# A change to a kernel

A Trainium2 kernel in raw Bass. Each change is traced through the code before it is run; then its result is given, and at the end why.

## The inputs

From the reference program:

~~~python
D_MODEL = 2048
BATCH = 1
SEQ = 128
DEPTH = 2
DEC_BATCH = 1
DEC_SEQ = 256
PAST_LEN = 128
GRID_W = 64
EXPAND = 2
E_MIX = EXPAND * D_MODEL
E_A = E_MIX // 2
E_B = E_MIX - E_A
HEAD_DIM = 128
N_HEADS_A = E_A // HEAD_DIM
NA_ROWS = 8
NA_COLS = 16
NA_QB = 16
NA_KS = NA_QB + NA_COLS
SHORT_CONV = 3
E_C = E_MIX
CONF_CONV = 31
N_EVEN = (DEPTH + 1) // 2
N_ODD = DEPTH // 2
ALPHA = (2.0 * DEPTH) ** 0.25
BETA = (8.0 * DEPTH) ** -0.25
LN_EPS = 1e-5
NEG_BIG = -1e30
kernel_name = "hybrid_natten_shortconv_conformer_dit_step"
_drawn_inputs = setup_inputs
def setup_inputs(seed: int = 0) -> dict:
    key = jax.random.key(seed)
    ks = jax.random.split(key, 24)
    f32 = jnp.float32
    nrm = lambda k, s: jax.random.normal(k, s, f32)
    return {
        "x_prompt": nrm(ks[0], (BATCH, SEQ, D_MODEL)),
        "x_sample": nrm(ks[1], (DEC_BATCH, DEC_SEQ, D_MODEL)),
        "cache_k": nrm(ks[2], (DEC_BATCH, N_EVEN, PAST_LEN, N_HEADS_A, HEAD_DIM)),
        "cache_v": nrm(ks[3], (DEC_BATCH, N_EVEN, PAST_LEN, N_HEADS_A, HEAD_DIM)),
        "c": nrm(ks[4], (DEC_BATCH, D_MODEL)),
        "c_ctx": nrm(ks[5], (D_MODEL,)),
        "w_ada": nrm(ks[6], (DEPTH, D_MODEL, 3 * D_MODEL)) * D_MODEL ** -0.5,
        "b_ada": nrm(ks[7], (DEPTH, 3 * D_MODEL)) * 0.01,
        "ln_g": 1.0 + 0.01 * nrm(ks[8], (DEPTH, D_MODEL)),
        "ln_b": 0.01 * nrm(ks[9], (DEPTH, D_MODEL)),
        "w_in_even": nrm(ks[10], (N_EVEN, D_MODEL, 4 * E_A + 4 * E_B)) * D_MODEL ** -0.5,
        "conv_short_w": nrm(ks[11], (N_EVEN, SHORT_CONV, E_B)) * SHORT_CONV ** -0.5,
        "rpb": 0.02 * nrm(ks[12], (N_EVEN, N_HEADS_A, 2 * NA_ROWS - 1, 2 * NA_COLS - 1)),
        "w_out_even": nrm(ks[13], (N_EVEN, E_MIX, D_MODEL)) * (E_MIX ** -0.5) * BETA,
        "w_in_odd": nrm(ks[14], (N_ODD, D_MODEL, 3 * E_C)) * D_MODEL ** -0.5,
        "conv_conf_w": nrm(ks[15], (N_ODD, CONF_CONV, E_C)) * CONF_CONV ** -0.5,
        "conv_conf_b": 0.01 * nrm(ks[16], (N_ODD, E_C)),
        "ln_conf_g": 1.0 + 0.01 * nrm(ks[17], (N_ODD, E_C)),
        "ln_conf_b": 0.01 * nrm(ks[18], (N_ODD, E_C)),
        "w_out_odd": nrm(ks[19], (N_ODD, E_C, D_MODEL)) * (E_C ** -0.5) * BETA,
    }
def setup_inputs(seed=0):
    import zlib
    import numpy as np
    out = dict(_drawn_inputs(seed))
    spreads = {}
    factors = {'cache_k': 4.48,
     'cache_v': 4.059,
     'b_ada': 5.251,
     'ln_g': 12.908,
     'ln_b': 12.911,
     'rpb': 200.0,
     'conv_conf_b': 23.292,
     'ln_conf_g': 200.0,
     'ln_conf_b': 200.0}
    for name, (base, spread) in spreads.items():
        noise = np.random.default_rng([zlib.crc32(name.encode()), seed]).standard_normal(out[name].shape)
        drawn = base * np.exp(spread * noise) if base else spread * noise
        out[name] = __import__('jax').numpy.asarray(drawn.astype(out[name].dtype))
    for name, factor in factors.items():
        out[name] = (out[name] * factor).astype(out[name].dtype)
    return out
~~~

## The kernel

This version passes the check below. Parts that the changes do not touch are left out, as marked.

~~~python
from contextlib import ExitStack
import concourse.bass as bass
from concourse import mybir
ALU = mybir.AluOpType
ACT = mybir.ActivationFunctionType
AX_X = mybir.AxisListType.X
F32 = mybir.dt.float32
F32R = mybir.dt.float32r
ds = bass.ds
P = 128
D = 2048
KD = D // P
TC, TL = 128, 256
T = TC + TL
E_MIX = 4096
KE = E_MIX // P
HEADS = 16
GRID_W = 64
ROWS = TL // GRID_W
NA_ROWS, NA_COLS = 8, 16
N_DR = 2 * ROWS - 1
SKEW_W = 2 * GRID_W
RPB_R, RPB_C = 2 * NA_ROWS - 1, 2 * NA_COLS - 1
# ... lines 24 to 28 left out
SLAB_K = 8
RING = 4
# ... lines 31 to 38 left out
class Phase:
    def __init__(self, before, bodies, order, first=0):
        self.bodies, self.order = bodies, order
# ... lines 42 to 44 left out
        self.nraw, self.nw, self.na = len(order), len(self.weights), len(self.maps)
# ... lines 46 to 59 left out
    def w(self, i, k):
        return self.w0 + k + i * self.nw
    def a(self, i, k):
        return self.a0 + k + i * self.na
# ... lines 64 to 68 left out
    def low(self, i, k):
        return k % 2, self.w0 // 2 + k // 2 + i * (self.nw // 2) + 1 + RING // 2
# ... lines 71 to 75 left out
CHUNK = 4 * P
PARTS = 8
# ... lines 78 to 89 left out
AHEAD = 6
FIRST_PAIRS = [[(0, 0), (1, 0)], [(2, 0), (3, 0)], [(4, 0), (5, 0)], [(0, 1), (1, 1)], [(2, 1), (3, 1)], [(4, 1), (5, 1)]]
FIRST_PAIRS += PAIRS[6:]
FIRST = Phase(None, 1, [("w", s, q) for pair in FIRST_PAIRS for s, q in pair])
FIRST_SLOTS = list(range(AHEAD)) * 2 + list(range(RING))
EVEN = Phase(FIRST, HEADS, _order, first=1)
# ... lines 96 to 100 left out
OUT_SLABS = [("w", s, q) for q in range(4) for s in range(4)]
# ... lines 102 to 105 left out
OUT0 = Phase(EVEN, 4, _order + OUT_SLABS[12:])
WITH_GATE = (1, 2, 4, 5, 7)
ODD_STRIPS, _order = [], []
def _strips(names, parts):
    first = len(ODD_STRIPS)
# ... lines 111 to 118 stand in the diff
    if _c > 1 and _c % 8 in WITH_GATE:
        _order += _strips([("g", _gate)], [(0, 0), (0, 1)])
        _gate += 1
# ... lines 122 to 126 left out
ODD = Phase(OUT0, 1, _order)
# ... lines 128 to 130 left out
NORM_FROM = ODD_TAIL // 2 + 5
# ... lines 132 to 137 left out
V_, K_, Q_, GA_, CG_, XIN_, BG_, GB_ = range(8)
ADDED = {}
for _t in range(KD):
    _body, _pair = (1, 3 + _t) if _t < 4 else (_t // 4 + 1, 1 + _t % 4) if _t < KD - 4 else (3, 6 + (_t > KD - 4))
    ADDED.setdefault((_body, _pair), []).append(_t)
POOLED = KD - 1
CALLS = (POOLED, KE - 2, POOLED)
BEFORE = (0, KD, KD + KE)
CLEARED = (1, 2 + POOLED, 3 + POOLED + KE - 2)
# ... lines 147 to 153 stand in the diff
        self.base, self.k, self.i, self.per = 0, 0, 0, 0
    def enter(self, i, per):
        self.base += self.k
        self.i, self.per, self.k = i, per, 0
    def leave(self, bodies):
# ... lines 159 to 164 left out
def program(nc, xT, w_ada, w_in_even, w_out_even, w_in_odd, w_out_odd, params, conf_w, rpb,
            cache_k, cache_v, mask, ident, yT, new_k, new_v):
    ctx = ExitStack()
    with ctx:
        sb = lambda name, shape, dt=F32: nc.alloc_sbuf_tensor(name, [P] + shape, dt)
        sem = lambda name: ctx.enter_context(nc.semaphore(name))
# ... lines 171 to 173 left out
        def placed(name, shape, dt, offset):
            return nc.alloc_sbuf_tensor_at(name, [P] + shape, dt, offset=offset)
        x = sb("x", [KD, T])
        at, _ = arena("input_or_high", KE * T * 4)
        h_hi = placed("h_hi", [KD, T], F32R, at)
        h_lo = placed("h_lo", [KD, T], F32R, at + KD * T * 4)
        o_hi = placed("o_hi", [KE, T], F32R, at)
        at, _ = arena("mixed", KE * T * 4)
# ... lines 182 to 186 left out
        w_hi = [sb(f"w_hi{s}", [SLAB_K, P], F32R) for s in range(RING)]
        w_lo = [sb(f"w_lo{s}", [SLAB_K, P], F32R) for s in range(RING)]
        beyond = at + MAP_RING * 8 * CHUNK
        w_hi.append(None)
# ... lines 191 to 196 stand in the diff
        mod_next = sb("mod_next", [2, KD, 2])
        eyes = sb("eye", [P + 2])
        eye, pick = eyes[:, 0:P], eyes[:, P:P + 2]
        ones = sb("ones", [P])
        at, _ = arena("blocks", 4 * T * 4)
# ... lines 202 to 205 left out
        at, _ = arena("sums", 4 * T * 4)
        assert at == below + 2 * T * 4
        w_hi[RING] = placed("w_hi_sums", [SLAB_K, P], F32R, below)
        w_lo[RING] = placed("w_lo_sums", [SLAB_K, P], F32R, below + SLAB_K * P * 4)
        total = placed("total", [T], F32, at)
        rstd = placed("rstd", [T], F32, at + T * 4)
# ... lines 212 to 217 stand in the diff
            nonlocal at
            n = 4
            for k in shape:
                n *= k
            t = placed(name, shape, F32, at)
# ... lines 223 to 236 left out
        at = base
        cw = scratch("cw", [KE, TAPS])
        PADW = T + 3 * HALO
        up = [scratch(f"up{e}", [PADW]) for e in range(2)]
# ... lines 241 to 244 left out
        at = base
        rows = scratch("rows", [2, CHUNK])
        bank = [nc.alloc_psum_tensor(f"bank{b}", [P, 512], F32) for b in range(8)]
        STRIP = bank[0:4]
        B_V, B_S0, B_S1, B_MISC = 4, 5, 6, 7
# ... lines 250 to 252 left out
        skew = nc.dram_tensor("skew", (HEADS, N_DR, GRID_W, SKEW_W), F32, kind="Internal").ap()
        gates = nc.dram_tensor("gates", (KE, P, T), F32, kind="Internal").ap()
# ... lines 255 to 261 stand in the diff
            a, b = PARAMS[name]
            return par[:, a:b]
        raw_landed = [sem(f"raw_landed{s}") for s in range(RING)]
        slots_found = sem("slots_found")
        map_landed = [sem(f"map_landed{m}") for m in range(MAP_RING)]
        map_used = sem("map_used")
        hi_ready = sem("hi_ready")
        lo_ready = [sem("lo_ready_even"), sem("lo_ready_odd")]
        slab_used = sem("slab_used")
        ada_used = sem("ada_used")
        bank_free = [sem(f"bank_free{s}") for s in range(RING)]
        x_landed = [sem(f"x_landed{j}") for j in range(GROUPS)]
        eye_landed, params_landed = sem("eye_landed"), sem("params_landed")
        cond_cleared = sem("cond_cleared")
        conf_w_landed = sem("conf_w_landed")
        cond_ready = sem("cond_ready")
        rows_out, turned, mod_ready = sem("rows_out"), sem("turned"), sem("mod_ready")
        gates_stored, gates_landed = [sem(f"gates_stored{e}") for e in range(2)], [sem(f"gates_landed{e}") for e in range(4)]
        consts_ready = sem("consts_ready")
        dve_step = sem("dve_step")
# ... lines 282 to 287 stand in the diff
        head_done = sem("head_done")
        skewed, bias_landed, cache_landed, bias_ready = (
            sem(n) for n in ("skewed", "bias_landed", "cache_landed", "bias_ready"))
        affine_done = sem("affine_done")
        kv_stored, kt_free, y_stored = sem("kv_stored"), sem("kt_free"), sem("y_stored")
        osplit_top, osplit_ready = sem("osplit_top"), sem("osplit_ready")
        z_added, z_ready, x_scaled, total_ready = (sem(n) for n in ("z_added", "z_ready", "x_scaled", "total_ready"))
        pool_centered = sem("pool_centered")
        mean_done, centered, squared, square_used, scaled, x_ready = (
            sem(n) for n in ("mean_done", "centered", "squared", "square_used", "scaled", "x_ready"))
        u_ready, pivot_ready, pivot_applied, energy_ready = (
            sem(n) for n in ("u_ready", "pivot_ready", "pivot_applied", "energy_ready"))
        mean_taken, mean_known, context_ready = sem("mean_taken"), sem("mean_known"), sem("context_ready")
        inv_var_ready, rstd_ready = sem("inv_var_ready"), sem("rstd_ready")
        sums_ready, mean_col_ready, mean_spread, rstd_spread = (
            sem(n) for n in ("sums_ready", "mean_col_ready", "mean_spread", "rstd_spread"))
        un_ready, us_ready, mixed_ready = (sem(n) for n in ("un_ready", "us_ready", "mixed_ready"))
# ... lines 305 to 307 left out
        def low_half(eng, ph, i, k):
            slot, _ = ph.raw(i, "w", k)
            mine = slot_of(ph, k)
            eng.wait_ge(hi_ready, ph.w(i, k) + 1)
            eng.tensor_tensor(w_lo[mine][:], raw[slot][:], w_hi[mine][:].bitcast(F32), ALU.subtract)\
               .then_inc(lo_ready[k % 2], 1)
        block = ctx.enter_context(nc.Block())
        @block.sync
        def _(sp):
# ... lines 317 to 321 left out
            def load(ph, i, r, src):
                slot = (ph.raw0 + r) % RING
                kind, k = ph.previous(r)
                if kind == "w":
                    odd, value = ph.low(i, k)
# ... lines 327 to 382 left out
        def _(pe):
# ... lines 384 to 386 left out
            def slab(ph, i, k, hi, lo, blocks_ready=None, t0=0, t1=SLAB_K):
                s, q = ph.weights[k]
                b, value = ph.bank(i, s)
                out = (strip_of(ph, s) if ph is FIRST else STRIP[b])[:, 0:T]
                slot = slot_of(ph, k)
                odd, ready = ph.low(i, k)
                if t0 == 0:
                    if q == 0 and not (ph is FIRST and s in (CG_, XIN_)):
                        pe.wait_ge(bank_free[b], value)
                    pe.wait_ge(lo_ready[odd], ready)
                for t in range(t0, t1):
                    kk = q * SLAB_K + t
                    last = q == ph.parts - 1 and t == SLAB_K - 1
                    if blocks_ready:
                        pe.wait_ge(blocks_ready[0], blocks_ready[1] + kk + 1)
                    pe.matmul(out, w_hi[slot][:, t, :], hi[:, kk, :], start=(kk == 0), stop=False)
                    pe.matmul(out, w_hi[slot][:, t, :], lo[:, kk, :], start=False, stop=False)
                    mm = pe.matmul(out, w_lo[slot][:, t, :], hi[:, kk, :], start=False, stop=last)
                if t1 == SLAB_K:
                    mm.then_inc(slab_used, 1)
# ... lines 407 to 443 left out
            for k in range(AHEAD, 2 * AHEAD):
                ahead(k, 6, SLAB_K)
# ... lines 446 to 455 stand in the diff
                for n in range(8):
                    ins = pe.transpose(bank[(B_V, B_MISC)[n // 4]][:, n % 4 * P:(n % 4 + 1) * P],
                                       part_late[:, n % 2, n // 2 * P:(n // 2 + 1) * P], eye)
                ins.then_inc(part_turned, 1)
            def even_head(i, first):
# ... lines 461 to 474 left out
                for j in range(3):
                    ins = pe.transpose(bank[B_V][:, j * P:(j + 1) * P], vT[:, j * P:(j + 1) * P], eye)
                ins.then_inc(att_T, 1)
                if first:
                    slab(FIRST, 0, 2 * BG_, h_hi, h_lo, None, SLAB_K // 2, SLAB_K)
# ... lines 480 to 491 stand in the diff
                    pe.matmul(bank[b][:, TL:TL + P], q_tile, kcT[:], start=True, stop=True)
                pe.matmul(bank[B_MISC][:, 0:P], qT[:, 0:TC], kT[:, 0:TC], start=True, stop=True).then_inc(att_S, 1)
                for k in range(2 * BG_ + first, 2 * BG_ + 3):
                    slab(EVEN, i, k, h_hi, h_lo)
# ... lines 496 to 501 left out
                pe.transpose(bank[B_S1][:, 2 * P:3 * P], prob[:, 6 * P:7 * P], eye).then_inc(att_PT, 1)
# ... lines 503 to 567 left out
            for t in range(HIGH_FIRST):
                pe.wait_ge(top_ready, KD + t + 1)
                for k in range(3):
                    if not t:
                        odd, ready = ODD.low(0, k)
# ... lines 573 to 593 left out
        def _(act):
            act.sem_inc(slab_used, RING)
            def split_high(ph, i, pair):
                for k in (2 * pair, 2 * pair + 1):
                    high_half(ph, i, k)
            def high_half(ph, i, k):
# ... lines 600 to 606 stand in the diff
                act.activation(w_hi[mine][:], raw[slot][:], ACT.Copy).then_inc(hi_ready, 1)
            act.wait_ge(params_landed, 16)
            act.wait_ge(cond_cleared, 1)
            act.activation(cond[:, :, 0:2], par_of("cond").rearrange("p (t c) -> p t c", c=2),
                           ACT.Silu).then_inc(cond_ready, 1)
            for t in range(KD):
                act.wait_ge(full_ready, t + 1)
                act.activation(h_hi[:, t, :], full[t % 2][:], ACT.Copy).then_inc(top_ready, 1)
                for k in {3: range(0, 6), 7: range(6, 9), 11: range(9, 12)}.get(t, ()):
                    high_half(FIRST, 0, k)
            def last_gate(i):
                act.wait_ge(slab_used, EVEN.used(i, GB_))
                act.activation(sgb[:], STRIP[GB_ % RING][:, 0:T], ACT.Silu).then_inc(bank_free[GB_ % RING], 1)
            def even_head(i, first):
                ph = FIRST if first else EVEN
                def strip_out(s, to, func):
                    act.wait_ge(slab_used, ph.used(i, s))
                    act.activation(to, strip_of(ph, s)[:, 0:T], func).then_inc(bank_free[s % RING], 1)
# ... lines 625 to 640 left out
                if not first:
                    split_high(EVEN, i, 5)
                strip_out(CG_, o[:, ds(i + HEADS, 1), :], ACT.Copy)
                if first:
                    split_high(FIRST, 0, 7)
                act.wait_ge(att_T, i + 1)
# ... lines 647 to 653 stand in the diff
                    p = prob[:, a * P:b * P]
                    act.activation(p, p, ACT.Exp, bias=stat[:, 0, n:n + 1],
                                   accum_out=stat[:, 1, n:n + 1]).then_inc(exp_ready, 1)
                act.wait_ge(recip_ready, i + 1)
                for n, (a, b) in enumerate(((0, 3), (3, 6), (6, 7))):
# ... lines 659 to 665 left out
                act.activation(probT[:, 4:7, :], bank[B_S1][:, 0:3 * P].rearrange("p (a b) -> p a b", a=3),
                               ACT.Copy).then_inc(pt_ready, 1)
# ... lines 668 to 670 left out
            act.wait_ge(slab_used, TOP_FREE)
            act.wait_ge(head_done, HEADS // 2 + 1)
# ... lines 673 to 675 left out
            for k in range(4, SLAB_K):
                act.activation(o_hi[:, k, :], o[:, k, :], ACT.Copy).then_inc(osplit_top, 1)
            def out_projection(ph, layer):
                def advance(n):
                    k = n - 2
                    if SLAB_K <= k < KE:
                        if k == SLAB_K:
                            act.wait_ge(head_done, HEADS + 1)
                            act.wait_ge(slab_used, ph.w0 + RING)
                        act.activation(o_hi[:, k, :], o[:, k, :], ACT.Copy).then_inc(osplit_top, 1)
                def body(i, first, last):
                    for pair in range(8):
# ... lines 688 to 690 left out
                        if not (last and pair == 7):
                            split_high(ph, i, pair + 1)
                        if first and layer:
                            odd_step(PAIRS_ODD + pair)
                        elif first:
                            for n in STEPS_OF.get(pair, ()):
# ... lines 697 to 704 stand in the diff
                    body(i, i == 0, bool(layer) and i == ph.bodies - 1)
            def square_of(call, t, src, ready, count):
                act.wait_ge(ready, count + t + 1)
# ... lines 708 to 710 left out
            def root(call, to, inverse):
                act.wait_ge(inv_var_ready, call + 1)
                act.activation(to, inverse, ACT.Sqrt).then_inc(rstd_ready, 1)
            def affine(layer, t):
                g, b = (par_of(n)[:, layer * KD + t:layer * KD + t + 1] for n in ("ln_g", "ln_b"))
# ... lines 716 to 730 stand in the diff
                act.wait_ge(slab_used, ODD.used(0, s))
                act.wait_ge(gates_stored[c % 2], 16 * (c // 2 + 1))
                b, _ = ODD.bank(0, s)
                act.activation(sg[c % 2][:], STRIP[b][:, 0:T], ACT.Silu).then_inc(bank_free[b], 1)
                evicted(act, ODD, 0, s)
                act.dma_start(gates[c], sg[c % 2][:]).then_inc(gates_stored[c % 2], 16)
            def sigmoid_out(s, c):
                act.wait_ge(slab_used, ODD.used(0, s))
# ... lines 739 to 747 left out
            def odd_step(n):
                for k in SPLIT.get(n, ()):
                    act.wait_ge(mixed_ready, k + 1)
                    if k == 0:
                        act.wait_ge(slab_used, ODD.w(0, ODD.nw - 5) + 1 + RING)
                    if k == KD // 2:
                        act.wait_ge(slab_used, OUT1.w0 + RING)
                    act.activation(o_hi[:, k, :], o[:, k, :], ACT.Copy).then_inc(osplit_top, 1)
# ... lines 756 to 761 left out
            for n in range(PAIRS_ODD):
                for s, (kind, c) in odd_ready(n):
                    if kind == "g":
# ... lines 765 to 771 stand in the diff
                for s, (kind, c) in odd_ready(n):
                    if kind == "b" and c == 3:
# ... lines 774 to 793 left out
        def _(dve):
            steps = Steps()
            def step(ins):
                ins.then_inc(dve_step, 1)
                dve.wait_ge(dve_step, steps.passed())
# ... lines 799 to 838 left out
            def finish(j):
                dve.wait_ge(turned, 2 * j + 2)
                for a in range(2):
# ... lines 842 to 844 left out
                    ins = dve.scalar_tensor_tensor(mod[:, a, 4 * j:4 * j + 4, :], got, float(a), bb, ALU.add, ALU.add)
# ... lines 846 to 854 left out
            mod_flat = mod[:].rearrange("p s t c -> p (s t c)")
            def even_head(i, first):
# ... lines 857 to 859 left out
                def map_ahead():
# ... lines 861 to 863 left out
                    for t in range(2):
                        for c in range(2):
                            w, by = raw_flat[slot][:, t * CHUNK:(t + 1) * CHUNK], cond[:, 2 * k + t, c:c + 1]
                            to = part[:, c, :]
                            if k == t == 0:
                                ins = dve.tensor_scalar(to, w, by, None, ALU.mult)
                            else:
                                ins = dve.scalar_tensor_tensor(to, w, by, to, ALU.mult, ALU.add)
                            if 2 * t + c < 3:
                                alternate(ins, starts=(k == 0 and t == 0 and c == 0))
                    ins.then_inc(ada_used, 1)
                    dve.wait_ge(ada_used, EVEN.a(i, k) + 1 + RING)
                def strip_ahead(n):
                    for h in range(2):
# ... lines 878 to 883 stand in the diff
                        for k in {1: (4, 5), 2: (6, 7), 3: (10, 11)}.get(j, ()):
                            low_half(dve, FIRST, 0, k)
# ... lines 886 to 899 left out
                dve.wait_ge(slab_used, (FIRST if first else EVEN).used(i, XIN_))
                evicted(dve, EVEN, i, CG_)
                dve.tensor_tensor(cx[:, 1:1 + TC], xin[:, 0:TC], mix[:, 0:TC], ALU.mult)
                ins = dve.tensor_tensor(cx[:, 2 + TC:2 + T], xin[:, TC:T], mix[:, TC:T], ALU.mult)
# ... lines 904 to 906 left out
                for tap in range(3):
                    wt = par_of("short_w")[:, ds(i + tap * KD, 1)]
                    for a, b, z in ((0, TC, 0), (TC, T, 1)):
# ... lines 910 to 912 left out
                        else:
                            ins = dve.scalar_tensor_tensor(dst, src, wt, dst, ALU.mult, ALU.add)
# ... lines 915 to 925 left out
                dve.tensor_scalar(stat[:, 0, :], stat[:, 2, :], -1.0, None, ALU.mult).then_inc(max_ready, 1)
                dve.wait_ge(exp_ready, 3 * i + 3)
                dve.reciprocal(stat[:, 3, :], stat[:, 1, :]).then_inc(recip_ready, 1)
                dve.wait_ge(slab_used, EVEN.used(i, BG_))
                ins = dve.tensor_tensor(mix, mix, STRIP[BG_ % RING][:, 0:T], ALU.mult)
# ... lines 931 to 933 left out
            def head_out(i):
                mix = o[:, ds(i + HEADS, 1), :].rearrange("p a b -> p (a b)")
                evicted(dve, EVEN, i, GB_)
                step(dve.tensor_tensor(mix, mix, sgb[:], ALU.mult))
                head = o[:, ds(i, 1), :].rearrange("p a b -> p (a b)")
# ... lines 939 to 950 stand in the diff
                even_head(i, False)
            steps.leave(EVEN.bodies - 1)
# ... lines 953 to 959 left out
            dve.wait_ge(head_done, HEADS + 1)
            ada_bias((2, 5))
            def odd_step(n):
                def scale(k):
                    dve.wait_ge(mean_taken, k + 1)
                    dve.tensor_tensor(o[:, k, :], o[:, k, :], rstd_bank, ALU.mult).then_inc(un_ready, 1)
# ... lines 966 to 973 left out
            def out_projection(ph, layer):
# ... lines 975 to 978 left out
                def body(i, first, last):
                    for pair in range(8):
# ... lines 981 to 991 left out
                        if i == 0 and pair == 5:
                            for t in range(4):
                                if layer:
                                    dve.wait_ge(x_ready, t + 1)
# ... lines 996 to 1001 stand in the diff
                            for t in range(4):
                                dve.wait_ge(z_added, 4 * layer + t + 1)
                                dve.tensor_tensor(x[:, t, :], x[:, t, :], bank[B_S0][:, 0:T], ALU.subtract)\
                                   .then_inc(z_ready, 1)
                        if i == 1 and pair in (3, 4, 5):
                            for t in range(4 * pair - 8, 4 * pair - 4):
                                if layer:
                                    dve.wait_ge(x_ready, t + 1)
                                dve.scalar_tensor_tensor(x[:, t, :], x[:, t, :], ALPHA, bank[B_S0][:, 0:T],
                                                         ALU.mult, ALU.subtract).then_inc(x_scaled, 1)
                        for s in {6: (0, 1), 7: (2, 3)}.get(pair, ()):
                            t = 4 * i + s
                            dve.wait_ge(slab_used, ph.used(i, s))
                            dve.wait_ge(x_scaled, KD * layer + t + 1)
                            for c, (a, b) in reversed(tuple(enumerate(((0, TC), (TC, T))))):
                                g = mod[:, 3 * layer + 2, t, c:c + 1]
                                ins = dve.scalar_tensor_tensor(x[:, t, a:b], STRIP[s][:, a:b], g, x[:, t, a:b],
# ... lines 1019 to 1021 left out
                                dve.wait_ge(z_added, 4 * layer + t + 1)
                            else:
# ... lines 1024 to 1029 stand in the diff
                    body(i, i == 0, bool(layer) and i == ph.bodies - 1)
            def late_product(i, m):
                slot, turn = OUT0.raw(i, "a", m)
                dve.wait_ge(raw_landed[slot], 16 * (turn + 1))
                for c in range(2):
                    w, by, to = raw_flat[slot][:, 0:CHUNK], cond[:, 4 * i + m, c:c + 1], part_late[:, c, :]
                    if i == m == 0:
                        ins = dve.tensor_scalar(to, w, by, None, ALU.mult)
                    else:
                        ins = dve.scalar_tensor_tensor(to, w, by, to, ALU.mult, ALU.add)
                ins.then_inc(ada_used, 1)
                dve.wait_ge(ada_used, OUT0.a(i, m) + 1 + RING)
# ... lines 1042 to 1055 left out
            def moments(call, width, mean=None):
                dve.wait_ge(mean_done, 1)
                dve.tensor_scalar(pivot[:], bank[B_S1][:, 0:T], 1.0 / width, None, ALU.mult).then_inc(mean_known, 1)
                dve.wait_ge(mean_known, call + 1)
                step(dve.scalar_tensor_tensor(rstd[:], bank[B_S1][:, 0:T], 1.0 / width, pivot[:], ALU.mult, ALU.mult))
                if mean is not None:
                    step(dve.tensor_copy(mean, pivot[:]))
                dve.wait_ge(square_used, BEFORE[call] + (KE if call == 1 else KD))
                step(dve.scalar_tensor_tensor(rstd[:], bank[B_S0][:, 0:T], 1.0 / width, rstd[:], ALU.mult, ALU.subtract))
                dve.reciprocal(rstd[:], rstd[:]).then_inc(inv_var_ready, 1)
            def token_moments(call):
# ... lines 1067 to 1073 stand in the diff
                dve.reciprocal(var_col, var_col).then_inc(inv_var_ready, 1)
                dve.wait_ge(mean_spread, call // 2 + 1)
            def mean_to_pool():
                dve.tensor_copy(pivot[:], bank[B_S1][:, 0:T]).then_inc(mean_known, 1)
            def center(t):
                dve.tensor_tensor(x[:, t, :], x[:, t, :], bank[B_S1][:, 0:T], ALU.subtract).then_inc(centered, 1)
            def scale(t):
                dve.tensor_tensor(x[:, t, :], x[:, t, :], bank[B_S0][:, 0:T], ALU.mult).then_inc(scaled, 1)
            def normalise_input():
# ... lines 1083 to 1085 left out
                for t in range(KD):
# ... lines 1087 to 1094 left out
                    dve.tensor_scalar(made[t % 3][:, 0:TC], x[:, t, 0:TC], mod_next[:, 0, t, 0:1],
                                      mod_next[:, 1, t, 0:1], ALU.mult, ALU.add).then_inc(context_ready, 1)
                    if t == 0:
# ... lines 1098 to 1107 stand in the diff
                for t in CENTERED_EARLY:
                    center(t)
                dve.wait_ge(rstd_spread, 2)
                for t in range(KD):
# ... lines 1112 to 1118 left out
                    for done in (t - 1,) if t < KD - 1 else (t - 1, t):
                        if done in AFFINE_BY_DVE:
                            dve.wait_ge(scaled, KD + done + 1)
                            g, b = (par_of(n)[:, KD + done:KD + done + 1] for n in ("ln_g", "ln_b"))
# ... lines 1123 to 1131 stand in the diff
            for e in range(2):
                step(dve.memset(acc[e], 0.0))
            dve.wait_ge(conf_w_landed, 16)
            def conv_tap(e, c, tap):
# ... lines 1136 to 1140 left out
                elif tap == 1:
                    for a0, b0, z in ((0, TC, 0), (TC, T, HALO)):
                        ins = dve.scalar_tensor_tensor(a[:, a0 + z:b0 + z], src[:, a0 + z:b0 + z], wt, pivot[:, a0:b0],
                                                       ALU.mult, ALU.subtract)
                elif tap < TAPS - 1:
                    ins = dve.scalar_tensor_tensor(a, src, wt, a, ALU.mult, ALU.add)
# ... lines 1147 to 1149 left out
                to = o[:, ds(c, 1), :].rearrange("p a b -> p (a b)")
                for a0, b0, z in ((0, TC, 0), (TC, T, HALO)):
                    ins = dve.scalar_tensor_tensor(to[:, a0:b0], src[:, a0 + z:b0 + z], wt, a[:, a0 + z:b0 + z],
                                                   ALU.mult, ALU.add)
                step(ins)
                for a0, b0, z in ((0, TC, 0), (TC, T, HALO)):
                    ins = dve.tensor_tensor(to[:, a0:b0], to[:, a0:b0], acc[1][:, a0 + z:b0 + z], ALU.add)
# ... lines 1157 to 1169 left out
            for c in range(KE):
                for tap in range(TAPS):
                    conv_tap(c % 2, c, tap)
                if c == 1:
                    dve.wait_ge(pivot_ready, 2)
                    step(dve.tensor_scalar(pivot[:], bank[B_S1][:, 0:T], 1.0 / P, None, ALU.mult))
                    for t in range(2):
                        ins = dve.tensor_tensor(o[:, t, :], o[:, t, :], pivot[:], ALU.subtract)
# ... lines 1178 to 1182 left out
            odd, ready = ODD.low(0, 2 * NORM_FROM)
# ... lines 1184 to 1191 left out
        def _(pool):
            pool.memset(cond[:], 0.0).then_inc(cond_cleared, 1)
            pool.sem_inc(kt_free, 1)
            def skew_of(first, last, dr0, dr1):
                at = first * RPB_R * RPB_C + (dr0 + NA_ROWS - ROWS) * RPB_C + NA_COLS - GRID_W
# ... lines 1197 to 1251 left out
            def odd_step(n):
                for k in NORM.get(n, ()):
                    pool.wait_ge(gates_landed[k % 4], 16 * (k // 4 + 1))
                    pool.wait_ge(us_ready, k + 1)
                    pool.tensor_tensor(o[:, k, :], o[:, k, :], lg[k % 4][:], ALU.mult).then_inc(mixed_ready, 1)
            def out_projection(ph, layer):
                def body(i, first, last):
                    for pair in range(8):
                        ends = i == ph.bodies - 1 and pair == 7
                        if not ends:
                            low_half(pool, ph, i, 2 * pair + 3)
                        if first and layer:
                            odd_step(PAIRS_ODD + pair)
# ... lines 1265 to 1272 stand in the diff
                for i in range(ph.bodies):
                    body(i, i == 0, bool(layer) and i == ph.bodies - 1)
            out_projection(OUT0, 0)
            pool.dma_start(cw[:], conf_w).then_inc(conf_w_landed, 16)
            odd, ready = ODD.low(0, 0)
            pool.wait_ge(lo_ready[odd], ready)
            low_half(pool, ODD, 0, 2)
# ... lines 1280 to 1291 stand in the diff
                low_half(pool, ODD, 0, 2 * n + 3)
                for s, (kind, c) in odd_ready(n):
# ... lines 1294 to 1316 left out
def kernel(**inputs):
# ... lines 1318 to 1348 left out
    for name in _INS:
        v = np.ascontiguousarray(a[name])
        arrays[f"in_{name}_dram"] = v
        args.append(nc.dram_tensor(f"in_{name}_dram", v.shape, mybir.dt.from_np(v.dtype), kind="ExternalInput").ap())
    for name, shape in _OUTS:
        args.append(nc.dram_tensor(f"out_{name}_dram", shape, F32, kind="ExternalOutput").ap())
# ... lines 1355 to 1358 left out
~~~

## The check

Each version is built for the chip and then run in the instruction-level simulator with its race detector on. The run must end, and the outputs must be finite and agree with the reference within bounds. A version can fail by a data race, a semaphore race, a deadlock, NaN or inf, wrong values, a read of memory that it has not written, or a refusal by the build. The simulator fills memory that was never written with NaN and refuses most reads of bytes that still belong to an earlier tile.

## Change 1, to the kernel above

~~~diff
--- before.py
+++ after.py
@@ -111,8 +111,8 @@
     ODD_STRIPS.extend(names)
     return [("w", first + n, q) for n, q in parts]
 _order += _strips([("a", 0), ("b", 0), ("g", 0)], [(n, q) for q in range(2) for n in range(3)])
-RAMP = [(k, t) for t in range(6) for k in range(3)] + [(0, 6), (0, 7)] + [(k, t) for t in (6, 7) for k in (1, 2)]
-RAMP += [(k, t) for k in (3, 4, 5) for t in range(5)] + [(k, t) for t in range(5, 8) for k in (3, 4, 5)]
+RAMP = [(k, t) for k0 in (0, 3) for t in range(SLAB_K) for k in range(k0, k0 + 3)]
+RAMP_SLABS = (3, 4, 5)
 _gate = 1
 for _c in range(1, KE):
     _order += _strips([("a", _c), ("b", _c)], [(0, 0), (1, 0), (0, 1), (1, 1)])
@@ -147,7 +147,7 @@
 CENTERED_BY_DVE = (0, 2, 4, 6, 8, 10)
 CENTERED_BY_POOL = tuple(t for t in range(KD) if t not in CENTERED_BY_DVE)
 CENTERED_EARLY = (0, 2)
-AFFINE_BY_DVE = (6, 11, 15)
+AFFINE_BY_DVE = (15,)
 AFFINE_BY_ACT = tuple(t for t in range(KD) if t not in AFFINE_BY_DVE)
 class Steps:
     def __init__(self):
@@ -191,6 +191,12 @@
         w_lo.append(None)
         w_hi.append(placed("w_hi_mixed", [SLAB_K, P], F32R, beyond))
         w_lo.append(placed("w_lo_mixed", [SLAB_K, P], F32R, beyond + SLAB_K * P * 4))
+        RAMP_SLOT, beside = {}, at + 4 * T * 4
+        for k in RAMP_SLABS:
+            RAMP_SLOT[k] = len(w_hi)
+            w_hi.append(placed(f"w_hi_ramp{k}", [SLAB_K, P], F32R, beside))
+            w_lo.append(placed(f"w_lo_ramp{k}", [SLAB_K, P], F32R, beside + SLAB_K * P * 4))
+            beside += 2 * SLAB_K * P * 4
         par = sb("par", [N_PARAMS])
         cond = sb("cond", [KD, 32])
         mod = sb("mod", [6, KD, 2])
@@ -212,6 +218,7 @@
         square = [placed(f"square{e}", [T], F32, at + (2 + e) * T * 4) for e in range(2)]
         mean_col, square_col, var_col, rstd_col = (rstd[:, 4 * n:4 * n + 3] for n in range(4))
         part = placed("part", [2, CHUNK], F32, at)
+        folded = placed("folded", [CHUNK], F32, at + 2 * CHUNK * 4)
         at, _ = arena("mixer_scratch", SCRATCH)
         base = at
         def scratch(name, shape):
@@ -255,7 +262,9 @@
         window = skew.rearrange("h r q c -> h r (q c)")[:, :, GRID_W - 1:GRID_W - 1 + GRID_W * (SKEW_W - 1)]\
             .rearrange("h r (q c) -> h q r c", q=GRID_W)[:, :, :, 0:GRID_W]
         def slot_of(ph, k):
-            return FIRST_SLOTS[k] if ph is FIRST and k < FIRST.nw else ph.w(0, k) % RING
+            if ph is FIRST and k < FIRST.nw:
+                return FIRST_SLOTS[k]
+            return RAMP_SLOT[k] if ph is ODD and k in RAMP_SLOT else ph.w(0, k) % RING
         def strip_of(ph, s):
             return bank[{CG_: B_V, XIN_: B_MISC}[s]] if ph is FIRST and s in (CG_, XIN_) else STRIP[s % RING]
         def par_of(name):
@@ -282,6 +291,7 @@
         full_ready, top_ready = sem("full_ready"), sem("top_ready")
         h_ready = sem("h_ready")
         part_turned, part_summed = sem("part_turned"), sem("part_summed")
+        half_moved, part_folded = sem("half_moved"), sem("part_folded")
         att_T, att_S, att_PT, att_O = (sem(n) for n in ("att_T", "att_S", "att_PT", "att_O"))
         vk_ready, max_ready, exp_ready, recip_ready, p_ready, pt_ready = (
             sem(n) for n in ("vk_ready", "max_ready", "exp_ready", "recip_ready", "p_ready", "pt_ready"))
@@ -446,10 +456,9 @@
             pe.wait_ge(h_ready, KD)
             pe.sem_inc(head_done, 1)
             def turn_partials(i):
-                pe.wait_ge(ada_used, EVEN.a(i, PARTS - 1) + 1 + RING)
-                for n in range(8):
-                    ins = pe.transpose(bank[B_S0 + n // 4][:, n % 4 * P:(n % 4 + 1) * P],
-                                       part[:, n % 2, n // 2 * P:(n // 2 + 1) * P], eye)
+                pe.wait_ge(part_folded, 2 * i)
+                for n in range(4):
+                    ins = pe.transpose(bank[B_S0][:, n * P:(n + 1) * P], folded[:, n * P:(n + 1) * P], eye)
                 ins.then_inc(part_turned, 1)
             def turn_late():
                 pe.wait_ge(ada_used, OUT0.a(OUT0.bodies - 1, 3) + 1 + RING)
@@ -480,12 +489,13 @@
                     evicted(pe, FIRST, 0, XIN_)
                 else:
                     slab(EVEN, i, 2 * XIN_, h_hi, h_lo)
+                    slab(EVEN, i, 2 * XIN_ + 1, h_hi, h_lo, None, 0, SLAB_K // 2)
                     turn_partials(i)
-                    slab(EVEN, i, 2 * XIN_ + 1, h_hi, h_lo)
+                    slab(EVEN, i, 2 * XIN_ + 1, h_hi, h_lo, None, SLAB_K // 2, SLAB_K)
                 evicted(pe, EVEN, i, Q_)
                 pe.wait_ge(cache_landed, 32 * i + 32)
                 if not first:
-                    pe.wait_ge(part_summed, 2 * i)
+                    pe.wait_ge(part_summed, i)
                 for qt, b in ((0, B_S0), (1, B_S1)):
                     q_tile = qT[:, TC + qt * P:TC + (qt + 1) * P]
                     pe.matmul(bank[b][:, 0:TL], q_tile, kT[:, TC:T], start=True, stop=True)
@@ -600,7 +610,9 @@
                 slot, turn = ph.raw(i, "w", k)
                 mine = slot_of(ph, k)
                 act.wait_ge(raw_landed[slot], 16 * (turn + 1))
-                if ph is not FIRST or k >= FIRST.nw:
+                if ph is ODD and k in RAMP_SLOT:
+                    act.wait_ge(slab_used, OUT0.w(OUT0.bodies - 1, 11) + 1 + RING)
+                elif ph is not FIRST or k >= FIRST.nw:
                     act.wait_ge(slab_used, ph.w(i, k) + 1)
                 elif k >= AHEAD:
                     act.wait_ge(slab_used, RING + k - AHEAD + 1)
@@ -647,7 +659,12 @@
                 act.wait_ge(kt_free, i + 1)
                 act.activation(vk[:].rearrange("p a b -> p (a b)"), bank[B_V][:, 0:3 * P], ACT.Copy).then_inc(vk_ready, 1)
                 if not first:
-                    split_high(EVEN, i, 6)
+                    high_half(EVEN, i, 2 * XIN_ + 2)
+                    act.wait_ge(ada_used, EVEN.a(i, PARTS - 1) + 1 + RING)
+                    for c in range(2):
+                        to, at = slice(c * P // 2, (c + 1) * P // 2), slice((1 - c) * P // 2, (2 - c) * P // 2)
+                        act.activation(folded[to, :], part[at, c, :], ACT.Copy).then_inc(half_moved, 1)
+                    high_half(EVEN, i, 2 * XIN_ + 3)
                     split_high(EVEN, i, 7)
                 act.wait_ge(max_ready, i + 1)
                 for n, (a, b) in enumerate(((0, 3), (3, 6), (6, 7))):
@@ -697,8 +714,10 @@
                                 advance(n)
                         for t in ADDED.get((i, pair), ()):
                             square_of(2 * layer, t, x, z_ready, KD * layer)
-                            if t == KD - 2:
+                            if t == KD - 4:
                                 act.activation(rstd[:, T - 1:T], ones[:, 0:1], ACT.Sqrt)
+                            for k in {KD - 2: (2, 3), KD - 1: (4,)}.get(t, ()) if not layer else ():
+                                high_half(ODD, 0, k)
                 for n in () if layer else STEPS_OF[-1]:
                     advance(n)
                 for i in range(ph.bodies):
@@ -716,15 +735,14 @@
                 act.activation(x[:, t, :], x[:, t, :], ACT.Identity, bias=b, scale=g).then_inc(x_ready, 1)
             out_projection(OUT0, 0)
             root(0, rstd_col, var_col)
-            split_high(ODD, 0, 1)
             for t in range(KD):
                 act.wait_ge(context_ready, t + 1)
                 act.activation(made[t % 3][:, TC:T], x[:, t, TC:T], ACT.Identity,
                                bias=mod_next[:, 1, t, 1:2], scale=mod_next[:, 0, t, 1:2]).then_inc(full_ready, 1)
                 act.wait_ge(full_ready, KD + t + 1)
                 act.activation(h_hi[:, t, :], made[t % 3], ACT.Copy).then_inc(top_ready, 1)
-                if t in (10, 11):
-                    high_half(ODD, 0, t - 6)
+                if t in (4, 13):
+                    high_half(ODD, 0, 5 if t == 4 else 6)
             for e in range(2):
                 act.sem_inc(gates_stored[e], 16)
             def gate_out(s, c):
@@ -765,7 +783,9 @@
                         gate_out(s, c)
                     elif kind == "b":
                         sigmoid_out(s, c)
-                if n > 1:
+                if n == 2:
+                    high_half(ODD, 0, 7)
+                elif n > 2:
                     split_high(ODD, 0, n + 1)
                 if 3 <= n < KD + 3:
                     affine(0, n - 3)
@@ -878,6 +898,8 @@
                         low_half(dve, FIRST if first else EVEN, i, 2 * n + 2 + h)
                         if not first and BESIDE[n] > h:
                             map_ahead()
+                        if not first and n == XIN_ and h == 0:
+                            fold_partials(i)
                 if first:
                     for j in range(GROUPS):
                         row_out(j, 0)
@@ -939,12 +961,16 @@
                 dve.wait_ge(att_O, i + 1)
                 evicted(dve, EVEN, i, GA_)
                 dve.tensor_tensor(head, head, bank[B_V][:, 0:T], ALU.mult).then_inc(head_done, 1)
+            def fold_partials(i):
+                dve.wait_ge(half_moved, 2 * i)
+                for c in range(2):
+                    own = slice(c * P // 2, (c + 1) * P // 2)
+                    dve.tensor_tensor(folded[own, :], folded[own, :], part[own, c, :], ALU.add).then_inc(part_folded, 1)
             def sum_partials(i):
                 dve.wait_ge(part_turned, i)
-                for h, b in enumerate((B_S0, B_S1)):
-                    dve.tensor_reduce(mod_flat[:, ds((i - 1) * 8 + 4 * KD + 4 * h, 4)],
-                                      bank[b][:, 0:4 * P].rearrange("p (a b) -> p a b", a=4), AX_X, ALU.add)\
-                       .then_inc(part_summed, 1)
+                dve.tensor_reduce(mod_flat[:, ds((i - 1) * 8 + 4 * KD, 8)],
+                                  bank[B_S0][:].rearrange("p (a b) -> p a b", a=8), AX_X, ALU.add)\
+                   .then_inc(part_summed, 1)
             even_head(0, True)
             with dve.Fori(1, EVEN.bodies) as i:
                 steps.enter(i - 1, EVEN_STEPS)
@@ -996,6 +1022,10 @@
                                 dve.tensor_scalar(x[:, t, :], x[:, t, :], ALPHA, None, ALU.mult).then_inc(x_scaled, 1)
                             if not layer:
                                 next_modulation()
+                        if not layer and i == 2 and pair == 0:
+                            dve.wait_ge(kv_stored, 32 * HEADS)
+                            for e in range(2):
+                                step(dve.memset(up[e][:], 0.0))
                         if i == 1 and pair == 2:
                             dve.wait_ge(pivot_ready, 2 * layer + 1)
                             step(dve.tensor_scalar(bank[B_S0][:, 0:T], bank[B_S1][:, 0:T], 1.0 / P, None, ALU.mult))
@@ -1024,6 +1054,10 @@
                                 ins.then_inc(z_ready, 1)
                                 dve.wait_ge(z_ready, KD * layer + t + 1)
                             dve.sem_inc(bank_free[s], 1)
+                            if not layer and t == KD - 2:
+                                odd, ready = ODD.low(0, 1)
+                                dve.wait_ge(lo_ready[odd], ready - 1)
+                                low_half(dve, ODD, 0, 1)
                 for n in () if layer else STEPS_OF[-1]:
                     advance(n)
                 for i in range(ph.bodies):
@@ -1067,7 +1101,7 @@
                 dve.wait_ge(sums_ready, call // 2 + 1)
                 dve.tensor_scalar(mean_col, bank[B_S1][:, T:T + 3], 1.0 / D, None, ALU.mult).then_inc(mean_col_ready, 1)
                 dve.wait_ge(mean_col_ready, call // 2 + 1)
-                step(dve.tensor_tensor(square_col, mean_col, mean_col, ALU.mult))
+                step(dve.scalar_tensor_tensor(square_col, bank[B_S1][:, T:T + 3], 1.0 / D, mean_col, ALU.mult, ALU.mult))
                 dve.wait_ge(square_used, BEFORE[call] + KD)
                 step(dve.scalar_tensor_tensor(var_col, bank[B_S0][:, T:T + 3], 1.0 / D, square_col,
                                               ALU.mult, ALU.subtract))
@@ -1098,10 +1132,6 @@
                         center(1)
                     else:
                         input_low(1, t - 1)
-                    if t == 12:
-                        odd, ready = ODD.low(0, 2)
-                        dve.wait_ge(lo_ready[odd], ready)
-                        low_half(dve, ODD, 0, 4)
                 input_low(1, KD - 1)
             def normalise_output():
                 mean_to_pool()
@@ -1123,9 +1153,6 @@
                             dve.tensor_scalar(x[:, done, :], x[:, done, :], g, b, ALU.mult, ALU.add)\
                                .then_inc(affine_done, 1)
             out_projection(OUT0, 0)
-            dve.wait_ge(kv_stored, 32 * HEADS)
-            for e in range(2):
-                step(dve.memset(up[e][:], 0.0))
             token_moments(0)
             normalise_input()
             step(dve.memset(pivot[:], 0.0))
@@ -1265,8 +1292,6 @@
                         for t in ADDED.get((i, pair), ()):
                             if t < POOLED:
                                 add_with_square(2 * layer, t, x, z_ready, KD * layer)
-                        if ends and not last:
-                            low_half(pool, ph, i, 2 * pair + 3)
                 if not layer:
                     pool.wait_ge(head_done, HEADS + 1)
                 clear_sums(2 * layer, D)
@@ -1280,12 +1305,12 @@
             pool.wait_ge(mean_known, 1)
             for t in range(2, KD):
                 pool.tensor_tensor(x[:, t, :], x[:, t, :], pivot[:], ALU.subtract).then_inc(pool_centered, 1)
-                if t == KD - 5:
-                    low_half(pool, ODD, 0, 3)
-            low_half(pool, ODD, 0, 5)
+                if t == 5:
+                    odd, ready = ODD.low(0, 1)
+                    pool.wait_ge(lo_ready[odd], ready)
+                if t in (5, 8, 10):
+                    low_half(pool, ODD, 0, {5: 3, 8: 4, 10: 5}[t])
             clear_sums(1, E_MIX)
-            odd, ready = ODD.low(0, 4)
-            pool.wait_ge(lo_ready[odd], ready)
             for n in range(2, PAIRS_ODD):
                 if n < NORM_FROM:
                     low_half(pool, ODD, 0, 2 * n + 2)
~~~

### Trace

1. Hunks in order.
   - RAMP becomes two blocks of three slabs, with slabs 3, 4, 5 named RAMP_SLABS.
   - AFFINE_BY_DVE shrinks to (15,).
   - Three hi/lo slots are placed at `at + 4 * T * 4`; `folded` is placed in the sums arena.
   - `slot_of` maps ODD slabs 3..5 to the new slots.
   - Semaphores half_moved and part_folded are new.
   - `turn_partials` does 4 transposes into B_S0, between two halves of slab 11; part_summed is waited at i.
   - ACT `high_half` gets a new wait, two partition-moving copies, earlier highs of ODD 2, 3, 4, and 5, 6 moved; the Sqrt warm-up moves to t = 12.
   - DVE adds `fold_partials`, one reduce, an earlier memset of `up`, and the low of ODD 1; it loses the low of ODD 4. `square_col` changes form.
   - Pool drops the low of ODD 1 and takes 3, 4, 5 at t = 5, 8, 10.

2. New slots, bytes. w_hi holds RING = 4 entries, then None, then w_hi_mixed, so slots 6, 7, 8 result. Each hi+lo pair is 2·8·128·4 = 8192 bytes, so 24576 in all. One block of `o` is 384·4 = 1536 bytes, so, with `o` at the mixed base, the slots cover o[4..19]. Is that memory free when ACT writes it? ACT waits `slab_used >= OUT0.w(3, 11) + 1 + RING`. OUT_SLABS is q-major, so slab 11 is (s=3, q=2), which reads blocks 16..23. After it only blocks 24..31 remain to be read. The writers of the low parts of o ran before PE read them. The wait covers the bytes.

3. Later writers of o[4..19]: the convolution writes o[c] for c = 4 only after strips a4, b4, which PE issues after slabs 3, 4, 5. The chain from PE through those strips to DVE orders the write. The offset of four blocks skips o[0..3].

4. Ring for the ordinary slots. ODD slab 6 uses slot 2 (last user slab 2), and its wait w(0,6)+1 means slab 2 is finished. Slab 7 uses slot 3 (last user OUT0 slab 15), and it waits for slab 3, which is stronger. Under the new RAMP, slabs 0, 1, 2 finish at t = 7 in that order, then 3, 4, 5 at t = 7, so slab_used still counts in order. The open groups sit in different strip banks.

5. ACT high order: pair 7 of body 3 gives ODD 0, 1 (k = 16, 17); after square 14 come 2, 3; after square 15 comes 4; then 5 at t = 4, 6 at t = 13, 7 at n = 2, and 8, 9 at n = 3. None is missing or doubled. Can high 2 block ACT? It needs OUT0 slab 14, which z_ready 15 already implied. Its raw slot was freed by low 14 at pair 6. High 4 needs low 0, which DVE's strip work in that pair is taken to make (lines 981 to 991 are left out). High 6 at t = 13 waits for slab 2 complete, hence blocks 0..7 high and low; DVE has these by its step 8, without ACT passing t = 13. No cycle arises.

6. Low order on lo_ready. Even: 0, then Pool's 2 after its wait on ODD.low(0,0), then 4, 6, all Pool. Odd: DVE's 1 waits `ready - 1`, which is Pool's OUT0 low 15. Pool waits ODD.low(0,1) at t = 5, then does 3 at t = 5 and 5 at t = 10, then 7 at n = 2. Every change of incrementing engine has a wait. Does Pool at t = 10 wait on hi 5, which ACT makes at t = 4? That needs context_ready 5, which needs only x blocks up to about 5 centred; Pool has done those. It closes. The removed wait on ODD.low(0,4) guarded DVE's increment, and Pool now makes that itself.

7. Folding. ACT writes folded[0:64] from part[64:128, 0] and folded[64:128] from part[0:64, 1]. DVE adds part[0:64, 0] and part[64:128, 1]. Both DVE inputs start in the same quadrant, 0 or 64, so the Vector hang named in the Trainium skill for SBUF inputs of different quadrants does not apply. Lower half holds c = 0, upper half c = 1.

8. Transposed, bank column n·128 + p. Viewed as a=8, b=64, index a = 2n + c. The former code had column block n with t = n//2, c = n%2, also 2t + c. Eight values go to (i-1)·8 + 64; i = 15 reaches 183 of 192. Values agree, and folded is fully written.

9. Counts: half_moved 2 per head, wait 2i; part_folded 2 per head, wait 2i; part_summed now 1 per head, wait i. For i = 1, 8, 15 these are 2/2/1, 16/16/8, 30/30/15. Reuse: DVE's next write of `part` follows its half_moved wait. ACT's next write of `folded` waits ada_used of head i+1, which DVE reaches after the sum, which waited part_turned. That chain orders it against the PE reads.

10. Space: folded is at offset 4096 with 2048 bytes, ending at 6144 = 4·T·4. It shares bytes with square0 and square1 and w_lo_sums. FIRST's slot 4 is done before head 1's maps; clear_sums follows `head_done, HEADS + 1`. Ordered.

11. Deadlock question in the head. DVE folds at n = XIN_ = 5, h = 0, after low 12; ACT makes high 12 first, then waits for all 8 maps. If a map stood at n = 5, h = 1 or later, ACT and DVE would block each other. BESIDE is left out, so this cannot be decided; maps must be done by h = 0. High 12 needs slab 8; PE is at slab 11's first half, which needs low 11, made at n = 4. Low 13 comes after the fold, as high 13 does. Otherwise no cycle.

12. The split of slab 11: `slab(..., 0, SLAB_K // 2)` waits at t0 == 0, and the increment comes only at t1 == SLAB_K. The transposes write B_S0, not the open strip bank. PE's score matmuls wait part_summed.

13. Memset of `up` in body 2, pair 0: after kv_stored 32·HEADS and DVE's own wait on head_done. `rows` (4096 bytes at base) overlaps up0 (from 3968), but belongs to the first head. The placement of part_late is left out; if it shared bytes with `up`, body 2 would spoil it. Nothing printed shows that.

14. `square_col` reads PSUM once and SBUF once; (sum/D)·mean is the same square. The Sqrt warm-up writes rstd column T-1 at t = 12, while token_moments uses columns 0..14. AFFINE lists are derived from each other; the store lines are left out.

15. Weighing: no printed line yields a fault. The riskiest new access is ACT's write of the ramp slots over o[4..19], closed by the wait on OUT0 slab 11. Residual risks are the unseen BESIDE (hang) and part_late (wrong values). The forecast is a pass.

Verdict before the run: it passes the check (chance of passing: 77 in 100).

### Result

The version failed with a data race.

~~~text
PsumBankConflict: PSUM bank conflict (core 0): PE WRITE(bank6) and the earlier DVE READ(bank6) both use PSUM bank 6, partitions 0-31, and nothing orders them: the earlier instruction is DVE instruction #1333 and engine PE is only synchronized with DVE instructions through #1332.
Prior Instruction I-14029 : DVE TensorScalarPtr wait:S[mean_col_ready]>=1 out=[dt.float32@rstd_79_set+4:[[384, 128], [1, 3]]] in=[dt.float32@bank6_set+384:[[512, 128], [1, 3]], 0.00048828125, dt.float32@rstd_79_set:[[384, 128], [1, 3]]] op0=AluOpType.mult reverse0=False op1=AluOpType.mult reverse1=False apply_transpose=False is_tensor_scalar_addr=False is_scalar_tensor_tensor=True is_tensor_tensor_scan=False negate_second_output=False  update:S[dve_step]++1
Current Instruction I-4442 :  PE Matmult wait:S[mean_col_ready]>=1 out=[dt.float32@bank6_set:[[512, 128], [1, 128]]] in=[dt.float32@eye_set:[[130, 128], [1, 128]], dt.float32@rstd_79_set:[[384, 128], [0, 128]]] start_tensor_calc=True stop_tensor_calc=True is_transpose=True tile_size=(128, 128) tile_position=(0, 0) 
~~~

## Trying a fix

The message pairs DVE instruction #1333, a read of bank6 at element 384 that yields `rstd` columns 4 to 6, with a PE write of bank6 columns 0 to 127. The read is the new `square_col` line. PE waits `mean_col_ready` at 1, which the preceding `mean_col` instruction raises, so PE knows DVE only through #1332. It may write bank 6 while DVE reads T:T+3; disjoint columns do not help, since the Trainium skill's page on PSUM guards by bank and quadrant. Change 1 swapped `mean_col * mean_col` for a second read of `bank[B_S1]` after the release. The repair must make `mean_col` the last read of that bank before the increment. `mean_col` already holds the mean, so squaring it suffices for both calls; delaying the increment would need another semaphore. `moments` was not changed.

~~~diff
--- before.py
+++ after.py
@@ -1102,5 +1102,5 @@
                 dve.tensor_scalar(mean_col, bank[B_S1][:, T:T + 3], 1.0 / D, None, ALU.mult).then_inc(mean_col_ready, 1)
                 dve.wait_ge(mean_col_ready, call // 2 + 1)
-                step(dve.scalar_tensor_tensor(square_col, bank[B_S1][:, T:T + 3], 1.0 / D, mean_col, ALU.mult, ALU.mult))
+                step(dve.tensor_tensor(square_col, mean_col, mean_col, ALU.mult))
                 dve.wait_ge(square_used, BEFORE[call] + KD)
                 step(dve.scalar_tensor_tensor(var_col, bank[B_S0][:, T:T + 3], 1.0 / D, square_col,
~~~

After the patch the last DVE read of bank 6 before PE's write is the one that raises `mean_col_ready`, so the wait covers it. The step count and the bytes stay as they were, and both squares read SBUF from the same partitions. The residual risk lies in the ramp slots over `mixed`, the order of low halves 1 to 7, and the earlier clear of `up`. Their counts agree, so a pass is likely. Chance of passing: 85 in 100.

The patched version passed the check.

The patch cures the fault: `square_col` again reads only SBUF after the release. It gives up that line of the change and keeps the rest; the patched version was not run on a chip. The try's "would need another semaphore" is false, and so is its "must": `step` could pace `mean_col`, and the second read could raise `mean_col_ready`. The pass tests no other hunk alone.

## Why change 1 failed

The rule that decides the case is the one in the PSUM page of the Trainium skill: two engines must not use one bank in the same quadrant unless something orders them. A wait on a semaphore covers only the instruction that raised it and what completed before that one.

Before the change `square_col` was the product of two SBUF operands, so `mean_col` was DVE's last use of that bank before PE's write.

A chip can be harmed too: the same page measures a TensorE write against a VectorE read as `PSUM_COLLISION` even at disjoint columns, with wrong data for the reader. Whether these two short accesses overlap on a chip was not tried.

The trace in hindsight. Step 14 went wrong: "`square_col` reads PSUM once and SBUF once; (sum/D)·mean is the same square." It checked operands and arithmetic and did not ask whether the new PSUM read is ordered. Step 1 had already reduced the hunk to "`square_col` changes form", without naming the bank.

The printed hunk showed the hazard: `.then_inc(mean_col_ready, 1)` stands two lines above the new read. PE's wait is not among the printed kernel lines; only the message shows it. Yet a semaphore apart from `dve_step`, and `dve.wait_ge(mean_spread, call // 2 + 1)` at the end of the function, point to another engine that consumes `mean_col` and answers. The later `center` and `scale` read `B_S1` and `B_S0` as spread results.

Step 15 ranked the ramp slots as the riskiest access and passed over this one. Its statement that no printed line yields a fault is false, and the forecast of a pass rested on it. Step 6 judged the removed Pool wait on `ODD.low(0, 4)` unneeded; the patched version passed without it. The byte and semaphore totals of steps 2, 8, 9 and 10 hold.

To carry over. When an operand is switched from an SBUF copy to the PSUM bank it came from, check that the new read is still ordered against another engine's next use of that bank in the same quadrant, for example by coming no later than the instruction whose increment releases that engine; different columns of the bank do not help.
